# A change to a kernel

A Trainium2 kernel in raw Bass. Each change is traced through the code before it is run; then its result is given, and at the end why.

## The inputs

From the reference program:

~~~python
D_MODEL = 2048
BATCH = 1
SEQ = 256
DEPTH = 1
D_CONV = D_MODEL // 2
CONV_GROUPS = 16
CONV_WIDTH = 3
D_ATTN = D_MODEL - D_CONV
N_HEADS = 8
HEAD_DIM = D_ATTN // N_HEADS
D_MIX = D_CONV + D_ATTN
D_IN = 4 * D_CONV + 4 * D_ATTN
MOBA_BLOCK = 256
MOBA_TOPK = 3
Q_CHUNK = 64
EPS = 1e-6
CONV_WIDTH_2 = D_MODEL // 2
CONV_KERNEL = 31
SSM_WIDTH = D_MODEL // 2
SSM_GROUP = 16
SSM_GROUPS = SSM_WIDTH // SSM_GROUP
SSM_STATE = 64
N_BRANCHES = 2
IN_WIDTH = 2 * CONV_WIDTH_2 + SSM_WIDTH + N_BRANCHES * D_MODEL
PEER_HEADS = 8
PEER_KEYS = 128
PEER_EXPERTS = PEER_KEYS * PEER_KEYS
PEER_QDIM = 256
PEER_HALF = PEER_QDIM // 2
PEER_TOPK = 16
PEER_TOKEN_BLOCK = 128
RMS_EPS = 1e-6
LN_EPS = 1e-5
DT_MIN = 1e-3
DT_MAX = 1e-1
_drawn_inputs = setup_inputs
def setup_inputs(seed=0):
    out = dict(first_inputs(seed))
    for name, value in second_inputs(seed + 1).items():
        if name != "x":
            out[name + "_2"] = value
    return out
def setup_inputs(seed=0):
    import zlib
    import numpy as np
    out = dict(_drawn_inputs(seed))
    spreads = {}
    factors = {'norm_mix_2': 3.772,
     'b_gate_2': 26.162,
     'conv_b_dw_2': 13.373,
     'conv_ln_g_2': 13.105,
     'conv_ln_b_2': 24.348,
     'ssm_a_re_2': 64.0,
     'ssm_a_im_2': 19.653,
     'ssm_log_dt_2': 20.602,
     'ssm_b_re_2': 31.662,
     'ssm_b_im_2': 31.44,
     'ssm_c_re_2': 32.6,
     'ssm_c_im_2': 30.749,
     'norm_final_2': 20.167,
     'norm_ffn_2': 13.841}
    for name, (base, spread) in spreads.items():
        noise = np.random.default_rng([zlib.crc32(name.encode()), seed]).standard_normal(out[name].shape)
        drawn = base * np.exp(spread * noise) if base else spread * noise
        out[name] = __import__('jax').numpy.asarray(drawn.astype(out[name].dtype))
    for name, factor in factors.items():
        out[name] = (out[name] * factor).astype(out[name].dtype)
    return out
~~~

## The kernel

This version passes the check below. Parts that the changes do not touch are left out, as marked.

~~~python
from contextlib import ExitStack, contextmanager
import concourse.bass as bass
import concourse.mybir as mybir
F32 = mybir.dt.float32
F32R = mybir.dt.float32r
I32 = mybir.dt.int32
U32 = mybir.dt.uint32
BF16 = mybir.dt.bfloat16
ALU = mybir.AluOpType
ACT = mybir.ActivationFunctionType
AX_X = mybir.AxisListType.X
P = 128
T = 256
TT = T // P
# ... lines 15 to 17 left out
KH = HALF // P
# ... lines 19 to 25 left out
CHUNK = 16
CHUNKS = T // CHUNK
TAPS2 = 31
PEER_H, PEER_K, KEYS = 8, 16, 128
# ... lines 30 to 32 left out
PICKS = PEER_H * PEER_K
KU = 8
UG = D - KU * P
CV = 1024
VG = D - CV
CBANKS = CV // 512
PRELOADED = (2, 3, 4)
QUERY_RING = [t for t in range(16) if t not in PRELOADED]
RING = 3
U_AT = len(QUERY_RING)
PAIR_SLABS = KEYS // 2
V_AT = U_AT + PAIR_SLABS
QUARTERS, QKEYS = 4, KEYS // 4
CLAIM = PAIR_SLABS // QUARTERS
BASE_ROWS, EARLY_ROWS, MORE_ROWS = 6, 4, 2
ROWS = BASE_ROWS + EARLY_ROWS + MORE_ROWS
EARLY_COUNT = 100
LATE_ORDER = (0, 1, 10, 11, 2, 3, 4, 5)
def row_of(s):
    if s < EARLY_COUNT:
        return s % (BASE_ROWS + EARLY_ROWS)
    if s < TT * PICKS:
        return (s - EARLY_COUNT) % BASE_ROWS
    return LATE_ORDER[(s - TT * PICKS) % len(LATE_ORDER)]
ROW = [row_of(s) for s in range(2 * TT * PICKS)]
USES = [ROW[:s].count(ROW[s]) for s in range(len(ROW))]
U_USES = [ROW[:TT * PICKS].count(b) for b in range(ROWS)]
GROUP = 4
# ... lines 61 to 66 stand in the diff
NHIGH = 2
PSLOTS = 2
SQ = 4
TILE_IN = 0
TILE_OUT = TILE_IN + 64
TILE_IN2 = TILE_OUT + 16
TILE_GATE = TILE_IN2 + 24
TILE_CV = TILE_IN2 + 56
TILE_VG = TILE_CV + 16
TILE_OUT2 = TILE_VG + 32
TILE_WQ = TILE_OUT2 + 16
TILES = TILE_WQ + 16
PLAIN = 2
SPLIT_OUT = 64 - PLAIN
SPLIT_BRANCH = SPLIT_OUT + 15
SPLIT_GATE = SPLIT_BRANCH + 4 + 7
SPLIT_VG = SPLIT_GATE + 32
SPLIT_OUT2 = SPLIT_VG + 16
SPLIT_AT = 6
LOW_BY_DMA = (11, 13, 15, 17, 19, 21, 23)
BRANCH_SPLIT = (6, 7, 8, 9, *LOW_BY_DMA)
FIRST_BY_DMA = SPLIT_GATE - len(LOW_BY_DMA)
SPLIT_SLABS = [*range(PLAIN, 64), *range(65, 80), *(80 + t for t in BRANCH_SPLIT), *range(80 + 24, 80 + 56), *range(80 + 56 + 8, 80 + 56 + 8 + 32)]
SPLIT_TILES = [*range(TILE_IN + PLAIN, TILE_OUT), *range(TILE_OUT + 1, TILE_IN2), *(TILE_IN2 + t for t in BRANCH_SPLIT), *range(TILE_GATE, TILE_CV),
               *range(TILE_VG + 1, TILE_OUT2, 2), *range(TILE_OUT2, TILE_WQ)]
def lows_by_vector(i):
    return i + 1 if i < FIRST_BY_DMA else i + 1 - len(LOW_BY_DMA)
O_OUT, O_GATE, O_Z, O_OUT2 = KD, 2 * KD, 3 * KD, 3 * KD + KH
# ... lines 95 to 124 left out
class Chain:
    def __init__(self, eng, sem):
        self.eng, self.sem, self.n, self.base = eng, sem, 0, 0
    def step(self, ins):
        ins.then_inc(self.sem, 1)
        self.n += 1
    def wait(self, but=0):
        self.eng.wait_ge(self.sem, self.base + (self.n - but))
    def do(self, ins):
        self.step(ins)
# ... lines 135 to 137 left out
        before = self.n
# ... lines 139 to 143 left out
def build(nc, d):
    ctx = ExitStack()
    with ctx:
        def sb(name, shape, dt=F32):
            return ctx.enter_context(nc.sbuf_tensor(name, shape, dt))
        def sem(name):
            return ctx.enter_context(nc.semaphore(name))
# ... lines 151 to 154 left out
        with nc.sbuf_tensor("below_pairs", [P, NSLAB, SLAB], F32), nc.sbuf_tensor("pairs", [P, QUARTERS, T, QKEYS], F32) as pairs:
# ... lines 156 to 161 left out
        work = sb("work", [P, 8192])
        scan_ws = sb("scan_ws", [P, 3584])
# ... lines 164 to 167 left out
        ps = ctx.enter_context(nc.psum_tensor("ps", [P, 8, 512], F32))
        norm_ws, params = scan_ws[:, 0:2048], scan_ws[:, 3072:3584]
# ... lines 170 to 178 left out
        gained_u = work[:, 0:KU * T].rearrange("p (k t) -> p k t", k=KU)
        gained_g = slots[:, 24 + KU:24 + KD, :]
        ln_rstd = norm_ws[:, 256:512]
        skip_diag = norm_ws[:, 0:512].rearrange("p (a b) -> p a b", a=4)
# ... lines 183 to 188 left out
        sdev, rstd = norm_ws[:, 0:512], norm_ws[:, 512:1024]
        sq_acc = norm_ws[:, 256:512]
        sq = norm_ws[:, 1024:2048].rearrange("p (a b) -> p a b", a=SQ)
# ... lines 192 to 198 left out
        att_qk, att_v = work[:, 0:512], work[:, 512:768]
        att_vtok = work[:, 768:1024].rearrange("p (a b) -> p a b", a=2)
        att_s, att_p, att_pt = work[:, 1024:1408], work[:, 1408:1792], work[:, 1792:2176]
        b_nat = work[:, 2176:3200].rearrange("p (c r h) -> p c r h", c=2, r=PAIRS)
        mask = work[:, 3200:3584]
        b_diag = work[:, 4096:6144].rearrange("p (c r h) -> p c r h", c=2, r=PAIRS)
        xs = work[:, :].rearrange("p (j c r k) -> p j c r k", j=CHUNK, c=2, r=HPAIRS)
        h_tok = norm_ws[:, 0:TT * UG].rearrange("p (a b) -> p a b", a=TT)
        y_tok = norm_ws[:, 0:TT * VG].rearrange("p (a b) -> p a b", a=TT)
        ssm_raw = slots_f[:, 56 * T:56 * T + 3 * PAIRS].rearrange("p (a b) -> p a b", a=3)
        ssm_tmp = slots_f[:, 58 * T:58 * T + 10 * PAIRS].rearrange("p (a b) -> p a b", a=10)
        x_sq = work[:, 0:4 * T].rearrange("p (a b) -> p a b", a=4)
        bt = slots_f[:, 56 * T:64 * T].rearrange("p (c a b) -> p c a b", c=2, a=KH)
        ct = slots_f[:, 48 * T:56 * T].rearrange("p (c a b) -> p c a b", c=2, a=KH)
        subt = slots_f[:, SUBT0 * T:(SUBT0 + 8) * T].rearrange("p (a b) -> p a b", a=16)
        key_f = slots_f[:, KEYS0 * T:64 * T]
        key_s = key_f.rearrange("p (t a b) -> p t a b", t=TT, a=16)
        w_q_early = [work[:, 2048 * (n + 1):2048 * (n + 2)] for n in range(len(PRELOADED))]
        tk = x_f[:, 0:2048]
        tk_s, tk_if = tk[:, 0:256], tk[:, 256:512]
        tk_iu = tk[:, 512:768].bitcast(U32)
        tk_cand, tk_best = tk[:, 768:1024], tk[:, 1024:1152]
        tk_pos, tk_hi, tk_lo = (tk[:, 1152 + 128 * n:1280 + 128 * n].bitcast(U32) for n in range(3))
        tk_hif, tk_lof = (tk[:, 1536 + 128 * n:1664 + 128 * n] for n in range(2))
        onehot = x_f[:, 2048:3072]
        first_key, second_key = x_f[:, 3072:3328], x_f[:, 3328:3584]
        second_half = x_f[:, 3584:3840].bitcast(BF16)[:, 0:TT * PICKS]
        keep = w_raw[:, NSLAB - 1, :]
        picks = keep[:, 0:256].bitcast(U32)
        gates, dots, pick_w = keep[:, 256:512], keep[:, 512:768], keep[:, 768:1024]
        first_t, second_t = keep[:, 1024:1280], keep[:, 1280:1536]
        whole_t, weight_t = keep[:, 1536:1792], keep[:, 1792:2048]
        iota_key = lam_f[:, :, :].rearrange("p a b -> p (a b)")
        iota16 = iota_key[:, 0:PEER_K]
# ... lines 233 to 239 stand in the diff
        y_out = pairs_f[:, 8192:12288].rearrange("p (t n) -> p t n", t=TT)
        out_junk = pairs_f[:, 12288:16384]
        rows = [work[:, 2048 + 1024 * n:3072 + 1024 * n] for n in range(BASE_ROWS)] \
            + [slots_f[:, n * T:n * T + 1024] for n in (24, 28, 40, 44)] + [work[:, 1024 * n:1024 * n + 1024] for n in range(MORE_ROWS)]
        ps_p = ps[:, 0:PSLOTS, 0:T]
        ps_w = ps[:, 0:PSLOTS, :].rearrange("p a (c t) -> p a c t", c=2)
        ps_m = ps[:, 2:4, :]
        ps_n, ps_s, ps_pt, ps_o = ps[:, 4, :], ps[:, 5, 0:384], ps[:, 6, 0:384], ps[:, 7, 0:T]
        ps_v = ps[:, 0:TT * CBANKS, :].rearrange("p (t c) n -> p t c n", t=TT)
        ps_bu = [ps[:, bank, :] for bank in (4, 5, 6, 7)]
        ps_turn, ps_keys = ps[:, 4, :], ps[:, 5, :]
        ps_x = ps[:, 4:8, :].rearrange("p (t c) n -> p t (c n)", t=TT)
        x_in = [sem(f"x_in{g}") for g in range(4)]
        raw_landed = [sem(f"raw_landed{b}") for b in range(NSLAB)]
        params_in, ssm_in, b_in, c_in, subk_in = (sem(n) for n in ("params_in", "ssm_in", "b_in", "c_in", "subk_in"))
        gain_turned, gain_spread, gain_ready = sem("gain_turned"), sem("gain_spread"), sem("gain_ready")
        consts_ready, mask_ready, c_signed = sem("consts_ready"), sem("mask_ready"), sem("c_signed")
        consts_set, mask_set = sem("consts_set"), sem("mask_set")
        eps_ready = sem("eps_ready")
        x_paired, x_squared = sem("x_paired"), sem("x_squared")
        gained = sem("gained")
        proj_done, proj_freed = sem("proj_done"), sem("proj_freed")
        w_high_ready, w_low_ready, minus_high = sem("w_high_ready"), sem("w_low_ready"), sem("minus_high")
        low_landed = [sem(f"low_landed{n}") for n in range(NHIGH)]
        o_high_ready, o_low_ready = sem("o_high_ready"), sem("o_low_ready")
        misc_done, misc_freed = sem("misc_done"), sem("misc_freed")
        bu_done, bu_freed, cy_done, skip_ready = sem("bu_done"), sem("bu_freed"), sem("cy_done"), sem("skip_ready")
        squared, sq_summed, acc_summed = sem("squared"), sem("sq_summed"), sem("acc_summed")
        rooted, rstd_ready, h_scaled = sem("rooted"), sem("rstd_ready"), sem("h_scaled")
        dve_step = sem("dve_step")
        bdiag_ready, powers_ready = sem("bdiag_ready"), sem("powers_ready")
        head_squared, head_summed, qk_ready, v_copied, v_turned, v_ready = (
            sem(n) for n in ("head_squared", "head_summed", "qk_ready", "v_copied", "v_turned", "v_ready"))
        scores_done, nmax_ready, exp_ready, probs_ready, probs_turned, pt_ready, out_done, out_ready = (
            sem(n) for n in ("scores_done", "nmax_ready", "exp_ready", "probs_ready", "probs_turned", "pt_ready",
                             "out_done", "out_ready"))
        half_read, zc_silu = sem("half_read"), sem("zc_silu")
        za_silu, yconv_raw, y_final = sem("za_silu"), sem("yconv_raw"), sem("y_final")
        scanned, z_ready, conv_done, centred, ln_scaled, conv_act = (
            sem(n) for n in ("scanned", "z_ready", "conv_done", "centred", "ln_scaled", "conv_act"))
        val_gated, merged = sem("val_gated"), sem("merged")
        first_done, first_out, first_scored, first_keys = (sem(n) for n in ("first_done", "first_out", "first_scored", "first_keys"))
        q_landed = [sem(f"q_landed{n}") for n in range(len(PRELOADED))]
        picks_ready, best_ready, best_exp = sem("picks_ready"), sem("best_ready"), sem("best_exp")
        iota_ready, keys_ready = sem("iota_ready"), sem("keys_ready")
        x_kept, x_back_in = sem("x_kept"), sem("x_back_in")
        tail_landed = [sem(f"tail_landed{n}") for n in range(RING)]
# ... lines 287 to 292 stand in the diff
            sem(n) for n in ("whole_turned", "dots_ready", "gelu_ready", "w_ready", "w_turned"))
        pair_ready, pair_done, pair_copied = sem("pair_ready"), sem("pair_done"), sem("pair_copied")
        gathered = [sem(f"gathered{n}") for n in range(ROWS)]
        row_free = [sem(f"row_free{n}") for n in range(ROWS)]
        block_done, x_turned, x_added = sem("block_done"), sem("x_turned"), sem("x_added")
        y_ready, out_squared, out_added, out_rooted, normed, stored = (
            sem(n) for n in ("y_ready", "out_squared", "out_added", "out_rooted", "normed", "stored"))
        def freed(n):
            return n + PSLOTS
        M_B = 0
        M_TOK, M_S = [M_B + 4, M_B + 5], []
        TOKENS = [(t, g) for t in range(TT) for g in range(KU // 4, 4)]
        def tokens_after(n):
            return (2, 3) if n == 3 else ()
        for n in range(16):
            for u in tokens_after(n):
                M_TOK.append(M_B + 4 + len(M_TOK) + len(M_S))
            if n in SCORE_AFTER:
                M_S.append(M_B + 4 + len(M_TOK) + len(M_S))
        block = ctx.enter_context(nc.Block())
        @block.sync
        def _(sp):
            for g in range(4):
                sp.dma_start(x_t[:, 4 * g:4 * g + 4, :], d["x"][:, 4 * g:4 * g + 4, :]).then_inc(x_in[g], 16)
            w_in, w_out, w_in2, w_val, w_gate, w_cv, w_out2, w_q = (d[n] for n in (
                "w_in", "w_out", "w_in_2", "ssm_w_val_2", "ssm_w_gate_2", "conv_w_out_2", "w_out_2", "peer_w_q_2"))
            def load(w, slab, last_tile):
                at = len(slab_ends)
                if at >= NSLAB:
# ... lines 322 to 389 left out
        def _(pool):
# ... lines 391 to 394 left out
                                    pattern=[[-1, P]], channel_multiplier=1).then_inc(consts_ready, 1)
            nc.gpsimd.memset(mask, 0.0).then_inc(mask_set, 1)
            pool.wait_ge(mask_set, 1)
            for lo in (0, 2 * P):
                nc.gpsimd.affine_select(out=mask[:, lo:lo + P], in_=mask[:, lo:lo + P], compare_op=ALU.is_ge,
                                        fill=-3.0e38, base=0, pattern=[[-1, P]],
                                        channel_multiplier=1).then_inc(mask_ready, 1)
            for n, t in enumerate(LOW_BY_DMA):
                i = FIRST_BY_DMA + n
                kind, m = BRANCH[t]
                pool.wait_ge(minus_high, n + 1)
                nc.gpsimd.dma_start(w_high[:, i % NHIGH, :], d["w_in_2"][BRANCH_SLAB[kind] + m],
                                    accum_op=ALU.add).then_inc(low_landed[i % NHIGH], 16)
            pool.wait_ge(merged, KD)
            nc.gpsimd.iota(iota_key, pattern=[[1, KEYS]], base=0, channel_multiplier=0,
                           allow_small_or_imprecise_dtypes=True).then_inc(iota_ready, 1)
            nc.gpsimd.iota(minus_key, pattern=[[0, 1]], base=0, channel_multiplier=-1,
                           allow_small_or_imprecise_dtypes=True).then_inc(iota_ready, 1)
            nc.gpsimd.memset(one_c, 1.0).then_inc(iota_ready, 1)
            part_of = {first * PEER_K: n + 1 for n, (first, last) in enumerate(HEAD_PARTS)} \
                | {PICKS + first * PEER_K: len(HEAD_PARTS) + n + 1 for n, (first, last) in enumerate(LATE_PARTS)}
            for g in range(TT * PICKS):
                if g in part_of:
                    pool.wait_ge(picks_ready, part_of[g])
                b = ROW[g]
                if USES[g] > 0:
                    pool.wait_ge(row_free[b], USES[g])
                elif b < BASE_ROWS:
                    pool.wait_ge(proj_done, TILE_WQ + PRELOADED[b // 2] + 1)
# ... lines 424 to 429 stand in the diff
                if USES[s] > 0:
                    pool.wait_ge(row_free[b], USES[s])
                if g < len(LATE_ORDER):
                    if b >= BASE_ROWS:
                        pool.wait_ge(u_done, PAIR_SLABS)
                    elif b in (2, 3):
                        pool.wait_ge(chosen, TT * GROUPS_T)
                    elif b in (4, 5):
                        pool.wait_ge(pair_done, TT * GROUPS_T)
                nc.gpsimd.indirect_dma_start(
                    rows[b], None, d["peer_v_rows"], bass.IndirectOffsetOnAxis(ap=picks[:, g:g + 1], axis=0),
                ).then_inc(gathered[b], 16)
        @block.tensor
        def _(pe):
            slabs = []
            def tile(tile0, t, operand, order=None, ready=None, between=None):
                kts = operand.shape[1]
                per = SLAB // kts // P
                n = t % per
                if n == 0:
                    pe.wait_ge(raw_landed[len(slabs) % NSLAB], 16 * (len(slabs) // NSLAB + 1))
                    slabs.append(tile0 + t)
                w = w_raw[:, (len(slabs) - 1) % NSLAB, :].rearrange("p (k n) -> p k n", k=kts)[:, :, n * P:(n + 1) * P]
                pe.wait_ge(proj_freed, tile0 + t + 1)
                order = list(range(kts)) if order is None else order
                for k in order:
                    if ready is not None:
                        pe.wait_ge(*ready(k))
                    mm = nc.tensor.matmul(ps_p[:, t % PSLOTS, :], w[:, k, :], operand[:, k, :], start=(k == order[0]),
# ... lines 459 to 461 left out
                mm.then_inc(proj_done, 1)
            def split_product(i, sub=0, kts=KD, order=None, ready=None, place=lambda k: k):
# ... lines 464 to 484 left out
                for k in order:
                    mm = nc.tensor.matmul(out, low[:, k, :], o_high[:, place(k), :], start=False, stop=(k == order[-1]))
                mm.then_inc(proj_done, 1)
            def wide_product(i, order=None, ready=None, place=lambda k: k):
# ... lines 489 to 501 left out
                for k in order:
                    mm = nc.tensor.matmul(out[:, 1, :], low[:, k, :], o_high[:, place(k), :], start=False, stop=(k == order[-1]))
                mm.then_inc(proj_done, 1)
            def out_product(t, order, ready):
# ... lines 506 to 509 left out
                for k in order:
                    pe.wait_ge(y_final, ready(k))
                    src = HC0 + k if k < KH else Q0 + k - KH
                    mm = nc.tensor.matmul(ps_p[:, t % PSLOTS, :], w[:, k, :], slot(src), start=(k == order[0]), stop=(k == order[-1]))
                mm.then_inc(proj_done, 1)
            def wide_pair(i, early, ready, place):
# ... lines 516 to 530 left out
                for j, (t, high, low, out) in enumerate(parts):
                    pe.wait_ge(w_low_ready, lows_by_vector(i + j))
                    for k in range(KD):
                        mm = nc.tensor.matmul(out[:, 1, :], low[:, k, :], o_high[:, place(k), :], start=False, stop=(k == KD - 1))
                    mm.then_inc(proj_done, 1)
# ... lines 536 to 553 left out
            for n in [*range(0, 8, 2), *range(8, KD)]:
                if n < 8:
                    pe.wait_ge(x_paired, n // 2 + 1)
                elif n < 12:
# ... lines 558 to 567 left out
            for head in range(HEADS):
# ... lines 569 to 572 left out
                nc.tensor.matmul(ps_n, ones[:, :], norm_ws[:, 1024:1536], start=True, stop=True).then_inc(head_summed, 1)
# ... lines 574 to 595 left out
            for t in range(8):
                wide_product(split_in(56 + t))
                for n in range(4):
                    if t < 2:
                        sum_square(4 * t + n, KH, 16, 10)
                    elif t in (4, 5):
# ... lines 602 to 619 left out
            def ssm_inputs(a):
# ... lines 621 to 623 left out
                for c in range(2):
                    for j in range(4):
                        if c == 0 and a > 0:
                            pe.wait_ge(bu_freed, 4 * (a - 1) + j + 1)
                        mm = nc.tensor.matmul(ps_bu[j][:, c * T:(c + 1) * T], bt[32 * j:32 * j + 32, c, a, :],
                                              slot(SSM0 + a)[32 * j:32 * j + 32, :], start=True, stop=True)
                mm.then_inc(bu_done, 1)
            def ssm_outputs(half):
                pe.wait_ge(scanned, half + 1)
                pe.wait_ge(c_signed, 1)
                for n in range(4):
# ... lines 635 to 638 left out
                    for c in range(2):
                        for j in range(4):
                            mm = nc.tensor.matmul(ps_bu[n][32 * j:32 * j + 32, 0:T].rearrange("p (j k) -> p j k", j=CHUNK), ct[:, c, a, 32 * j:32 * j + 32],
                                                  xs[:, :, c, 4 * n + j, :], start=False, stop=(c == 1), skip_group_check=True)
                    mm.then_inc(cy_done, 1)
            pe.wait_ge(misc_freed, M_B + 4)
            first = BRANCH.index(("ssm", 0)) + 1
            for t in range(len(BRANCH)):
                if t in BRANCH_SPLIT:
                    split_product(SPLIT_BRANCH + BRANCH_SPLIT.index(t), ready=(lambda k: O_GATE + k + 1) if t == SPLIT_AT else None)
                elif t == 0:
# ... lines 650 to 654 left out
            for t in range(32):
# ... lines 656 to 659 left out
                elif SSM_IN <= t < SSM_IN + 4:
                    ssm_inputs(t - SSM_IN + 4)
                elif t == LN_MEAN:
# ... lines 663 to 665 left out
                    for n in range(KH):
                        mm = nc.tensor.matmul(ps_n[:, 0:T], ones[:, :], slot(CONV0 + n), start=(n == 0), stop=(n == KH - 1))
                    mm.then_inc(centred, 1)
                elif t == LN_VAR:
# ... lines 670 to 685 left out
            def sum_tokens():
                pe.wait_ge(rooted, 14)
                pe.wait_ge(sq_summed, 56 + KD)
                for t in range(TT):
                    mm = nc.tensor.matmul(ps_n[:, 8 * t:8 * t + 8], sq_acc[:, t * P:(t + 1) * P], ones[:, 0:8], start=True, stop=True)
                mm.then_inc(acc_summed, 1)
            def score(bank, h, t):
                for c in range(2):
                    mm = nc.tensor.matmul(bank[:, (2 * t + c) * P:(2 * t + c + 1) * P],
                                          slot(2 * h + c)[:, t * P:(t + 1) * P], subt[:, 2 * h + c, :], start=True, stop=True)
                return mm
# ... lines 697 to 711 left out
            def query_tile(n):
                w = query_slab(n)
                pe.wait_ge(proj_freed, TILE_WQ + n + 1)
                for k in range(KD):
                    mm = nc.tensor.matmul(ps_p[:, n % PSLOTS, :], w[:, k, :], gained_q(k), start=(k == 0), stop=(k == KD - 1))
                mm.then_inc(proj_done, 1)
            def first_head(t, n):
# ... lines 719 to 722 left out
                for k in range(KD):
                    if n == t == 0:
                        pe.wait_ge(gained, 2 * KD + k + 1)
                    mm = nc.tensor.matmul(ps_p[:, n % PSLOTS, cols], w[:, k, :], gained_q(k)[:, cols], start=(k == 0), stop=(k == KD - 1))
                mm.then_inc(first_done if t == 0 else proj_done, 1)
# ... lines 728 to 733 left out
            def turn_keys(t):
                pe.wait_ge(second_ready, t + 1)
                if t > 0:
                    pe.wait_ge(keys_copied, t)
                cols = slice(t * PICKS, (t + 1) * PICKS)
                nc.tensor.transpose(ps_keys[:, 0:P], first_key[:, cols], ident[:, :])
                nc.tensor.transpose(ps_keys[:, P:2 * P], second_key[:, cols], ident[:, :]).then_inc(keys_turned, 1)
            def pair_tiles(s):
                n = U_AT + s
                pe.wait_ge(tail_landed[n % RING], 16 * (n // RING + 1))
                if s > 1:
                    pe.wait_ge(u_evicted, s - 1)
                w = w_raw[:, n % RING, 0:2 * KU * P].rearrange("p (h k n) -> p h k n", h=2, k=KU)
                for h in range(2):
                    for k in range(KU):
                        mm = nc.tensor.matmul(ps[:, 6 + s % 2, h * T:(h + 1) * T], w[:, h, k, :], gained_u[:, k, :], start=(k == 0),
                                              stop=(k == KU - 1))
                mm.then_inc(u_done, 1)
            def choose(g):
                c = g // 2
                if g % 2 == 0:
                    pe.wait_ge(hot_ready, c + 1)
                if g >= 4:
                    pe.wait_ge(chosen_summed, g - 3)
                for a in range(GROUP):
                    tok = GROUP * g + a
                    mm = nc.tensor.matmul(ps[:, g % 4, a * P:(a + 1) * P], turned_hot[:, c % 2, tok % CHUNK_T, :], pairs[:, :, tok, :],
                                          start=True, stop=True)
                mm.then_inc(chosen, 1)
            def turn_whole(t):
                pe.wait_ge(chosen_summed, GROUPS_T * (t + 1))
                nc.tensor.transpose(ps_turn[:, t * P:(t + 1) * P], whole_t[:, t * P:(t + 1) * P], ident[:, :]).then_inc(whole_turned, 1)
            def turn_weights(t):
                pe.wait_ge(w_ready, t + 1)
# ... lines 768 to 777 stand in the diff
                n = V_AT + i // 2
                w = w_raw[:, n % RING, 0:2 * CV].rearrange("p (h n) -> p h n", h=2)
                for c in range(CBANKS):
                    mm = nc.tensor.matmul(ps_v[:, t, c, :], pairs[:, i // QKEYS, t * P:(t + 1) * P, i % QKEYS], w[:, i % 2, c * 512:(c + 1) * 512],
                                          start=(i == 0), stop=(i == KEYS - 1), skip_group_check=True)
                return mm
            def value_landed(s):
                n = V_AT + s
                pe.wait_ge(tail_landed[n % RING], 16 * (n // RING + 1))
            def spread_gain():
                pe.wait_ge(gain_turned, KD)
                for c in range(4):
                    nc.tensor.matmul(ps[:, 4 + c, :], ones[:, :], gain_diag[:, c * 512:(c + 1) * 512], start=True,
                                     stop=True).then_inc(gain_spread, 1)
            def residual_tokens(t):
                pe.wait_ge(x_back_in, 16)
                for k in range(CV // P):
                    nc.tensor.matmul(ps_v[:, t, k // 4, (k % 4) * P:(k % 4 + 1) * P], x_back[:, k, t * P:(t + 1) * P], ident[:, :],
                                     start=False, stop=False, skip_group_check=True)
                pe.wait_ge(gain_ready, 4)
                for k in range(VG // P):
                    tr = nc.tensor.transpose(ps_x[:, t, k * P:(k + 1) * P], x_back[:, CV // P + k, t * P:(t + 1) * P], ident[:, :])
                tr.then_inc(x_turned, 1)
            first_head(0, 0)
            sum_tokens()
            first_head(0, 1)
            for u in range(2):
                tokens(u)
            pe.wait_ge(first_out, 2)
            pe.wait_ge(subk_in, 16)
            score(ps[:, 5, :], 0, 0).then_inc(first_scored, 1)
# ... lines 809 to 823 left out
            for g in range(GROUPS_T + 1):
                choose(g)
            turn_whole(0)
            for g in range(GROUPS_T + 1, GROUPS_T + AHEAD - 1):
                choose(g)
            turn_weights(0)
            choose(GROUPS_T + AHEAD - 1)
            for g in range(GROUPS_T):
                if g == GROUPS_T - HELD + 1:
                    turn_whole(1)
                elif g == GROUPS_T - 2:
                    turn_weights(1)
                place(g)
                if g + AHEAD < GROUPS_T:
                    choose(GROUPS_T + g + AHEAD)
            for g in range(GROUPS_T, TT * GROUPS_T):
                place(g)
            pe.wait_ge(pair_copied, TT * GROUPS_T)
            for s in range(PAIR_SLABS - DRAIN_SLABS):
                if s == CLAIM + 4:
                    spread_gain()
                elif s in (CLAIM + 8, CLAIM + 10):
                    residual_tokens((s - CLAIM - 8) // 2)
                value_landed(s)
                for h in range(2):
                    for t in range(TT):
                        mm = value_tile(2 * s + h, t)
                mm.then_inc(v_done, 1)
            for t in range(TT):
                for s in range(PAIR_SLABS - DRAIN_SLABS, PAIR_SLABS):
                    if t == 0:
                        value_landed(s)
                    for h in range(2):
                        mm = value_tile(2 * s + h, t)
                mm.then_inc(block_done, 1)
        @block.scalar
        def _(act):
# ... lines 861 to 951 left out
            for t in range(8):
                if t == 4:
                    act.wait_ge(yconv_raw, 1)
                for n in range(4):
                    if t < 2:
                        square(4 * t + n, 16, slot(Q0 + 4 * t + n))
                    elif t in (4, 5):
# ... lines 959 to 967 left out
                elif t == 2:
                    nc.scalar.activation(slot(ZA0, KH), slot(ZA0, KH), ACT.Silu).then_inc(za_silu, 1)
                elif t == 5:
# ... lines 971 to 973 left out
            for k in range(KD):
# ... lines 975 to 977 left out
                elif k >= KH:
# ... lines 979 to 994 left out
            def ssm_matrices(n):
# ... lines 996 to 1000 left out
                elif n == 12:
# ... lines 1002 to 1025 left out
            for t, (kind, n) in enumerate(BRANCH):
# ... lines 1027 to 1034 left out
                elif t in (SPLIT_AT, SPLIT_AT + 1):
# ... lines 1036 to 1046 left out
            for t in range(32):
# ... lines 1048 to 1053 left out
                elif t == SSM_OUT + 1:
                    for a in range(4):
                        ssm_gelu(a)
                elif t == LN_MEAN:
                    act.wait_ge(centred, 1)
                    nc.scalar.activation(sdev[:, 0:T], ps_n[:, 0:T], ACT.Copy, scale=1.0 / HALF).then_inc(rooted, 1)
                elif t == LN_SQUARE:
# ... lines 1061 to 1063 left out
                elif t == LN_VAR:
                    root(14, 56, HALF, ln_eps_c)
                elif t == LN_OUT:
# ... lines 1067 to 1070 left out
            for t in range(16):
# ... lines 1072 to 1074 left out
                elif t < 8:
                    skip_matrix(t)
                elif t in (11, 13):
# ... lines 1078 to 1123 left out
            token_scaled(keys_of(0, 0), ps[:, 5, 0:2 * KEYS], 0).then_inc(first_keys, 1)
# ... lines 1125 to 1140 left out
            def keys_out(t):
                cols = slice(t * PICKS, (t + 1) * PICKS)
                act.wait_ge(keys_turned, t + 1)
                act_copy(first_t[:, cols], ps_keys[:, 0:P])
                act_copy(second_t[:, cols], ps_keys[:, P:2 * P]).then_inc(keys_copied, 1)
            def spread_second(c):
                src = d["second_kept"].rearrange("t p n -> (t p n)")[c * CHUNK_T * P:(c + 1) * CHUNK_T * P]
                act.dma_start(spread[:, c % 2, :], src.unsqueeze(0).broadcast_to([P, CHUNK_T * P])).then_inc(spread_in[c % 2], 16)
# ... lines 1149 to 1158 left out
            def pair_out(g):
                act.wait_ge(pair_done, g + 1)
                act_copy(pairs[:, :, GROUP * g:GROUP * (g + 1), :].rearrange("p q t i -> p t q i"),
                         ps[:, 6 + g % 2, :].rearrange("p (t q i) -> p t q i", t=GROUP, q=QUARTERS)).then_inc(pair_copied, 1)
# ... lines 1163 to 1167 left out
            for s in range(PAIR_SLABS):
                if s == 20:
                    softmax_exp(0)
                elif s == 28:
                    keys_out(0)
                elif s == 2 * CLAIM:
                    for b in range(BASE_ROWS, BASE_ROWS + EARLY_ROWS):
                        act.wait_ge(row_free[b], U_USES[b])
                elif s == 44:
                    softmax_exp(1)
                elif s == 45:
                    keys_out(1)
                elif s == 3 * CLAIM:
# ... lines 1181 to 1183 left out
                elif s == PAIR_SLABS - 2:
                    for b in (2, 3):
                        act.wait_ge(row_free[b], U_USES[b])
# ... lines 1187 to 1190 left out
                act_copy(pairs[:, q, :, i:i + 2].rearrange("p t i -> p i t"), ps[:, 6 + s % 2, :].rearrange("p (i t) -> p i t", i=2)).then_inc(u_evicted, 1)
            chunks = GROUPS_T // 2
# ... lines 1193 to 1197 left out
            for g in range(GROUPS_T):
                if g == GROUPS_T - HELD + 1:
# ... lines 1200 to 1204 left out
            for g in range(GROUPS_T, TT * GROUPS_T):
# ... lines 1206 to 1210 left out
            for c in range(4):
                act.wait_ge(gain_spread, c + 1)
                act_copy(gain_b[:, c * 512:(c + 1) * 512], ps[:, 4 + c, :]).then_inc(gain_ready, 1)
# ... lines 1214 to 1227 left out
        def _(dve):
# ... lines 1229 to 1338 left out
            scal(t0, t1, 1.0, None, ALU.is_equal, ALU.bypass)
            stt(t0, t1, 3.0, t0, ALU.is_equal, ALU.add)
# ... lines 1341 to 1351 left out
            scal(t2, t1, 1.0, None, ALU.is_equal, ALU.bypass)
            stt(t2, t1, 2.0, t2, ALU.is_equal, ALU.add)
# ... lines 1354 to 1378 left out
            while n < CHUNK:
                re, im = powers[:, 0, 0:n, :], powers[:, 1, 0:n, :]
                by_re, by_im = (powers[:, c, n - 1, :].unsqueeze(1).broadcast_to([P, n, PAIRS]) for c in range(2))
# ... lines 1382 to 1392 left out
            f_re, f_im = (lam_f[:, 2 + c, :].unsqueeze(2).broadcast_to([P, PAIRS, GCH]) for c in range(2))
            pw3 = att_qk.rearrange("p (a b) -> p a b", b=GCH)
            pw4 = work[:, 1024:1536].rearrange("p (a b) -> p a b", b=GCH)
# ... lines 1396 to 1406 left out
            def conv_tap(tap):
                lag = 2 - tap
                for n in range(KH):
                    w = params[:, C_CONV + tap * KH + n:C_CONV + tap * KH + n + 1]
                    u, y = slot(CG0 + n), slot(HC0 + n)
                    if lag == 0:
                        ins = v.tensor_scalar(y, u, w, None, ALU.mult)
                    else:
                        ins = v.scalar_tensor_tensor(out=y[:, lag:T], in0=u[:, 0:T - lag], scalar=w, in1=y[:, lag:T],
                                                     op0=ALU.mult, op1=ALU.add)
                    own.step(ins)
                own.wait()
            dve.wait_ge(mask_ready, 2)
            for head in range(HEADS):
# ... lines 1421 to 1447 left out
                elif head == HEADS - 1:
# ... lines 1449 to 1487 left out
            def add_residual(tile0, split0, q0):
                for n in range(KD + 2):
# ... lines 1490 to 1498 left out
                    elif n > 3:
# ... lines 1500 to 1512 left out
            prod = [norm_ws[:, 1024 + 512 * n:1536 + 512 * n] for n in range(2)]
            def scan(half):
                dve.wait_ge(bu_freed, 16 * (half + 1))
                pairs = slice(HPAIRS * half, HPAIRS * half + HPAIRS)
                def rotate(here, source, j, width):
                    by_re, by_im = (prod[n][:, 0:2 * HPAIRS * width].rearrange("p (c r k) -> p c r k", c=2, r=HPAIRS) for n in range(2))
                    part = lambda c: source[:, c].unsqueeze(1).broadcast_to([P, 2, HPAIRS, width])
                    power = lambda table: table[:, :, j, pairs].unsqueeze(3).broadcast_to([P, 2, HPAIRS, width])
# ... lines 1521 to 1558 left out
            def centre():
                dve.wait_ge(rooted, 13)
                acc = slots[:, CONV0:CONV0 + KH, :]
                own.do(v.tensor_tensor(acc, acc, sdev[:, 0:T].unsqueeze(1).broadcast_to([P, KH, T]), ALU.subtract))
# ... lines 1563 to 1576 left out
            def beside_scan(j):
                if j == 5:
                    centre()
                elif j == 10:
                    scale_conv()
                elif j in LOW_STEPS:
# ... lines 1583 to 1641 left out
            def head_picks(t, h):
# ... lines 1643 to 1651 left out
                own.do(v.tensor_tensor(tk_cand.rearrange("p (a b) -> p a b", a=16),
                                       s4[:, h, 0, :].unsqueeze(2).broadcast_to([P, 16, 16]),
                                       s4[:, h, 1, :].unsqueeze(1).broadcast_to([P, 16, 16]), ALU.add))
                best16([tk_cand], [tk_best[:, h * 16:(h + 1) * 16]], [tk_pos[:, h * 16:(h + 1) * 16]])
            def experts(t, first, last):
# ... lines 1657 to 1669 left out
                for c, (pos, e) in enumerate(((tk_hif, e1), (tk_lof, e2))):
                    own.do(v.tensor_tensor(hot, pos[:, at].unsqueeze(2).broadcast_to([P, n, 16]),
                                           iota16.unsqueeze(1).broadcast_to([P, n, 16]), ALU.is_equal))
                    own.do(v.tensor_tensor(hot4, hot4, i4[:, :, c, :].unsqueeze(2).broadcast_to([P, last - first, PEER_K, 16]), ALU.mult))
                    own.do(v.tensor_reduce(e, hot, AX_X, ALU.add))
                ids = picks[:, t * P + first * PEER_K:t * P + last * PEER_K]
                ins = v.scalar_tensor_tensor(out=ids, in0=e1, scalar=float(KEYS), in1=e2, op0=ALU.mult, op1=ALU.add)
                ins.then_inc(picks_ready, 1)
            def less_best(t):
# ... lines 1679 to 1683 left out
                v.tensor_tensor(g, best, best[:, :, 0:1].broadcast_to([P, PEER_H, PEER_K]), ALU.subtract).then_inc(best_ready, 1)
            def softmax(t):
# ... lines 1686 to 1689 left out
                own.do(v.tensor_tensor(g, g, head_rs.unsqueeze(2).broadcast_to([P, PEER_H, PEER_K]), ALU.mult))
            def dot_row(g):
                b = ROW[g]
                dve.wait_ge(gathered[b], 16 * (USES[g] + 1))
                v.scalar_tensor_tensor(out=rows[b], in0=rows[b], scalar=1.0, in1=h_tok[:, g // PICKS, :], op0=ALU.mult,
                                       op1=ALU.mult, accum_out=dots[:, g:g + 1]).then_inc(row_free[b], 1)
            def choose(g):
                dve.wait_ge(chosen, g + 1)
                for a in range(GROUP):
                    tok = GROUP * g + a
                    picked = ps[:, g % 4, a * P:(a + 1) * P]
                    ins = v.scalar_tensor_tensor(out=picked, in0=iota_key, scalar=first_t[:, tok:tok + 1], in1=picked, op0=ALU.is_equal,
                                                 op1=ALU.mult, accum_out=whole_t[:, tok:tok + 1])
                ins.then_inc(chosen_summed, 1)
            def sum_dots(t):
                cols = slice(t * PICKS, (t + 1) * PICKS)
                dve.wait_ge(whole_turned, t + 1)
                v.scalar_tensor_tensor(out=dots[:, cols], in0=ps_turn[:, t * P:(t + 1) * P], scalar=token_rs[:, t:t + 1], in1=dots[:, cols],
                                       op0=ALU.mult, op1=ALU.add).then_inc(dots_ready, 1)
            def weigh(t):
                cols = slice(t * PICKS, (t + 1) * PICKS)
                dve.wait_ge(gelu_ready, t + 1)
                v.tensor_tensor(pick_w[:, cols], pick_w[:, cols], gates[:, cols], ALU.mult).then_inc(w_ready, 1)
            def weights_out(t):
                dve.wait_ge(w_turned, t + 1)
                own.do(v.tensor_copy(weight_t[:, t * P:(t + 1) * P], ps_turn[:, 2 * P + t * P:2 * P + (t + 1) * P]))
            def place(g):
                if g > 1:
# ... lines 1718 to 1726 stand in the diff
                dve.wait_ge(gathered[b], 16 * (USES[s] + 1))
                if g % PICKS == 0:
                    v.tensor_scalar(y_tok[:, t, :], rows[b], pick_w[:, g:g + 1], None, ALU.mult).then_inc(row_free[b], 1)
                else:
                    v.scalar_tensor_tensor(out=y_tok[:, t, :], in0=rows[b], scalar=pick_w[:, g:g + 1], in1=y_tok[:, t, :],
                                           op0=ALU.mult, op1=ALU.add).then_inc(row_free[b], 1)
                dve.wait_ge(row_free[b], USES[s] + 1)
            def add_residual_rows(t):
                dve.wait_ge(x_turned, t + 1)
                v.tensor_tensor(y_tok[:, t, :], y_tok[:, t, :], ps_x[:, t, 0:VG], ALU.add).then_inc(y_ready, 1)
            def finish(t):
                dve.wait_ge(out_squared, TT + CBANKS * (t + 1))
                v.tensor_reduce(out_ss[:, t:t + 1], out_cols[:, t, 0:CBANKS + 1], AX_X, ALU.add).then_inc(out_added, 1)
                dve.wait_ge(out_rooted, t + 1)
                own.do(v.reciprocal(out_rs[:, t:t + 1], out_sd[:, t:t + 1]))
                dve.wait_ge(gain_ready, 4)
                for part in range(4):
                    cols = slice(part * 512, (part + 1) * 512)
                    src = ps_v[:, t, part, :] if part < CBANKS else y_tok[:, t, part * 512 - CV:part * 512 - CV + 512]
                    v.scalar_tensor_tensor(out=y_out[:, t, cols], in0=src, scalar=out_rs[:, t:t + 1],
                                           in1=gain_b[:, cols], op0=ALU.mult, op1=ALU.mult).then_inc(normed, 1)
            def row_dots(first, last):
                for g in range(first, last):
                    dot_row(g)
            head_picks(0, 0)
            experts(0, 0, 1)
            dve.wait_ge(misc_freed, M_TOK[1] + 1)
            row_dots(0, 7)
# ... lines 1755 to 1776 left out
            less_best(1)
            dve.wait_ge(misc_freed, M_TOK[3] + 1)
            row_dots(108, 160)
            softmax(0)
            row_dots(160, 240)
            softmax(1)
            row_dots(240, TT * PICKS)
            dve.wait_ge(keys_copied, TT)
            for g in range(TT * PICKS - len(set(ROW[TT * PICKS - BASE_ROWS:TT * PICKS])), TT * PICKS):
                dve.wait_ge(row_free[ROW[g]], U_USES[ROW[g]])
            for g in range(GROUPS_T + 1):
                choose(g)
            sum_dots(0)
            for g in range(GROUPS_T + 1, GROUPS_T + 3):
                choose(g)
            weigh(0)
            for g in range(GROUPS_T + 3, GROUPS_T + AHEAD - 1):
                choose(g)
            weights_out(0)
            choose(GROUPS_T + AHEAD - 1)
            for g in range(GROUPS_T):
                if g == GROUPS_T - HELD + 1:
                    sum_dots(1)
                elif g == GROUPS_T - 3:
                    weigh(1)
                elif g == GROUPS_T - 1:
                    weights_out(1)
                place(g)
                if g > 0 and g - 1 + AHEAD < GROUPS_T:
                    choose(GROUPS_T + g - 1 + AHEAD)
            for g in range(GROUPS_T, TT * GROUPS_T):
                place(g)
            for g in range(TT * PICKS):
                add_row(g)
                if g == PICKS + 64:
                    add_residual_rows(0)
                    dve.wait_ge(y_ready, 1)
            add_residual_rows(1)
            dve.wait_ge(y_ready, 2)
            for t in range(TT):
                finish(t)
_DIRECT = ["w_in", "w_out", "w_in_2", "conv_w_out_2", "ssm_w_val_2", "ssm_w_gate_2", "w_out_2", "peer_w_q_2"]
_IN_SLABS = ("w_in", "w_out", "w_in_2", "conv_w_out_2", "ssm_w_val_2", "ssm_w_gate_2", "w_out_2", "peer_w_q_2")
def in_slabs(w):
    kts = w.shape[0] // P
    n = SLAB // kts
    return w.reshape(kts, P, w.shape[1] // n, n).transpose(2, 1, 0, 3).reshape(-1, P, SLAB)
def table_parts(u, v):
    u_dense = u[:, 0:KU * P].reshape(PAIR_SLABS, 2, P, KU, P).transpose(0, 4, 1, 3, 2).reshape(PAIR_SLABS, P, 2 * KU * P)
    v_dense = v[:, 0:CV].reshape(PAIR_SLABS, 2, P, CV).transpose(0, 2, 1, 3).reshape(PAIR_SLABS, P, 2 * CV)
    return {"peer_u_dense": u_dense, "peer_v_dense": v_dense, "peer_u_rows": u[:, KU * P:], "peer_v_rows": v[:, CV:]}
def by_partition(a):
    return a.reshape(-1, P).T
def turned(inputs, np):
    params = np.zeros((P, 512), np.float32)
    columns = {C_NORM: "norm_gain", C_MIX: "norm_mix_2", C_FFN: "norm_ffn_2", C_COUT: "conv_out_gain", C_AOUT: "attn_out_gain",
               C_CONV: "conv_w", C_QG: "q_norm_gain", C_KG: "k_norm_gain", C_GATE: "b_gate_2", C_CB: "conv_b_dw_2",
               C_LNG: "conv_ln_g_2", C_LNB: "conv_ln_b_2", C_SKIP: "ssm_d_2", C_TAP: "conv_w_dw_2"}
    for c, name in columns.items():
        a = by_partition(inputs[name][0])
        params[:, c:c + a.shape[1]] = a
    params[:, C_FINAL:C_FINAL + KD] = by_partition(inputs["norm_final_2"])
    def states(a):
        return a.reshape(PAIRS, 2 * STATE).T
    log_dt = np.broadcast_to(inputs["ssm_log_dt_2"][0][:, None], (GROUPS, STATE))
# ... lines 1842 to 1869 left out
~~~

## The check

Each version is built for the chip and then run in the instruction-level simulator with its race detector on. The run must end, and the outputs must be finite and agree with the reference within bounds. A version can fail by a data race, a semaphore race, a deadlock, NaN or inf, wrong values, a read of memory that it has not written, or a refusal by the build. The simulator fills memory that was never written with NaN and refuses most reads of bytes that still belong to an earlier tile.

## Change 1, to the kernel above

~~~diff
--- before.py
+++ after.py
@@ -61,6 +61,7 @@
 GROUPS_T = P // GROUP
 CHUNK_T = 8
 AHEAD, HELD = 6, 6
+POOLED = GROUPS_T - 5
 DRAIN_SLABS = 3
 SLAB = 2048
 NSLAB = 4
@@ -233,7 +234,8 @@
         spread = scan_ws[:, 2048:3072].bitcast(BF16).rearrange("p (a b) -> p a b", a=2)
         turned_hot = work[:, 4096:6144].rearrange("p (a t n) -> p a t n", a=2, n=P)
         first_hot = work[:, 6144:7168].rearrange("p (a t n) -> p a t n", a=2, n=P)
-        second_hot = work[:, 7168:8192].rearrange("p (a t n) -> p a t n", a=2, n=P)
+        second_hot = [work[:, 7168 + 512 * n:7680 + 512 * n].rearrange("p (t n) -> p t n", n=P) for n in range(2)] \
+            + [norm_ws[:, 0:512].rearrange("p (t n) -> p t n", n=P)]
         pairs_f = pairs[:, :, :, :].rearrange("p q t i -> p (q t i)")
         x_back = pairs_f[:, 0:4096].rearrange("p (k t) -> p k t", k=KD)
         gain_diag, gain_b = pairs_f[:, 4096:6144], pairs_f[:, 6144:8192]
@@ -287,6 +289,7 @@
         u_done, u_evicted, v_done = sem("u_done"), sem("u_evicted"), sem("v_done")
         second_ready, second_kept, keys_turned, keys_copied = sem("second_ready"), sem("second_kept"), sem("keys_turned"), sem("keys_copied")
         spread_in = [sem(f"spread_in{n}") for n in range(2)]
+        second_hot_ready = sem("second_hot_ready")
         spread_abs, hot_ready = sem("spread_abs"), sem("hot_ready")
         chosen, chosen_summed = sem("chosen"), sem("chosen_summed")
         whole_turned, dots_ready, gelu_ready, w_ready, w_turned = (
@@ -424,6 +427,19 @@
                 nc.gpsimd.indirect_dma_start(
                     rows[b], None, d["peer_u_rows"], bass.IndirectOffsetOnAxis(ap=picks[:, g:g + 1], axis=0),
                 ).then_inc(gathered[b], 16)
+            pool.wait_ge(keys_copied, 1)
+            for g in range(POOLED):
+                if g < 2:
+                    pool.wait_ge(row_free[5], U_USES[5])
+                elif g == 2:
+                    pool.wait_ge(chosen_summed, 1)
+                else:
+                    pool.wait_ge(pair_done, g - 2)
+                    pool.wait_ge(pair_ready, g - 1)
+                for a in range(GROUP):
+                    tok = GROUP * g + a
+                    ins = nc.gpsimd.tensor_scalar(second_hot[g % 3][:, a, :], iota_key, second_t[:, tok:tok + 1], None, ALU.is_equal)
+                ins.then_inc(second_hot_ready, 1)
             for g in range(TT * PICKS):
                 s = TT * PICKS + g
                 b = ROW[s]
@@ -768,10 +784,12 @@
                 nc.tensor.transpose(ps_turn[:, 2 * P + t * P:2 * P + (t + 1) * P], pick_w[:, t * PICKS:(t + 1) * PICKS], ident[:, :]).then_inc(w_turned, 1)
             def place(g):
                 pe.wait_ge(pair_ready, g + 1)
+                if g < POOLED:
+                    pe.wait_ge(second_hot_ready, g + 1)
                 if g > 1:
                     pe.wait_ge(pair_copied, g - 1)
                 for a in range(GROUP):
-                    mm = nc.tensor.matmul(ps[:, 6 + g % 2, a * P:(a + 1) * P], second_hot[:, g % 2, a, :], first_hot[:, g % 2, a, :],
+                    mm = nc.tensor.matmul(ps[:, 6 + g % 2, a * P:(a + 1) * P], second_hot[g % 3][:, a, :], first_hot[:, g % 2, a, :],
                                           start=True, stop=True)
                 mm.then_inc(pair_done, 1)
             def value_tile(i, t):
@@ -1718,9 +1736,12 @@
                     dve.wait_ge(pair_done, g - 1)
                 for a in range(GROUP):
                     tok = GROUP * g + a
-                    v.tensor_scalar(first_hot[:, g % 2, a, :], iota_key, first_t[:, tok:tok + 1], weight_t[:, tok:tok + 1], ALU.is_equal, ALU.mult)
-                    ins = v.tensor_scalar(second_hot[:, g % 2, a, :], iota_key, second_t[:, tok:tok + 1], None, ALU.is_equal)
-                ins.then_inc(pair_ready, 1)
+                    ins = v.tensor_scalar(first_hot[:, g % 2, a, :], iota_key, first_t[:, tok:tok + 1], weight_t[:, tok:tok + 1], ALU.is_equal, ALU.mult)
+                if g < POOLED:
+                    ins.then_inc(pair_ready, 1)
+                else:
+                    v.tensor_tensor(second_hot[g % 3], iota_key.unsqueeze(1).broadcast_to([P, GROUP, P]),
+                                    second_t[:, GROUP * g:GROUP * (g + 1)].unsqueeze(2).broadcast_to([P, GROUP, P]), ALU.is_equal).then_inc(pair_ready, 1)
             def add_row(g):
                 s = TT * PICKS + g
                 b, t = ROW[s], g // PICKS
~~~

### Trace

1. Hunks in order.
- `POOLED = GROUPS_T - 5`: GROUPS_T = 128/4 = 32, so POOLED = 27.
- `second_hot` goes from two slots in work[7168:8192] to three [P, 4, 128] slots: work[7168:7680], work[7680:8192] and norm_ws[0:512].
- A new semaphore `second_hot_ready`.
- The Pool stream gains 27 groups of four `tensor_scalar`, between the u gathers and the v gathers.
- PE `place` waits on `second_hot_ready` for g < 27 and reads `second_hot[g % 3]`.
- Vector `place` writes only `first_hot` for g < 27. For g >= 27 it adds one `tensor_tensor` into `second_hot[g % 3]`.

2. Overlaps of the slots. `rows[5]` is work[2048+5120 : 3072+5120] = work[7168:8192], so slots 0 and 1 are row 5. `norm_ws` is scan_ws[0:2048]. With UG = VG = 1024, both `h_tok` and `y_tok` are norm_ws[0:2048]. Slot 2 is therefore h_tok[:, 0, 0:512] early and y_tok[:, 0, 0:512] later. `spread` starts at scan_ws 2048 and stays clear.

3. Can Pool g = 0, 1 overwrite row 5 while it is in use? The wait is `row_free[5] >= U_USES[5]`. Row 5 is used 10 times for s < 100 and 156/6 = 26 times after, so 36. All 36 gathers are issued by Pool beforehand, and each `dot_row` increments once. The wait means every u reader of row 5 is done.

4. Can Pool g = 2 overwrite `h_tok` while a dot reads it? It waits `chosen_summed >= 1`, set by Vector's `choose(0)`. Before that, Vector waits `keys_copied >= 2` and the final row_free counts of rows 0 to 5. Rows 6 to 9 were last read at s = 96..99. Their count is awaited by ACT at s == 2*CLAIM = 32, ahead of `keys_out(1)` at s == 45, which gives the second `keys_copied`. So all the dots lie before the write.

5. Pool operands. `second_t` columns run up to 4*27 - 1 = 107, inside t = 0, and `keys_copied >= 1` follows ACT's copy of them. All operands are in SBUF. `iota_key` is Pool's own write; each core reads the partitions it wrote. Also, Pool waits `picks_ready`, which comes from Vector's `experts`, a reader of `iota16`; Vector's own wait on iota_ready is among left-out lines.

6. Reuse of the three slots on the Pool side. At g = 3, `pair_done >= 1` means place(0), the last reader of slot 0, is done. At g = 14, `pair_done >= 12` means place(11) is done, slot 2. At g = 26, `pair_done >= 24` covers place(23). In general g - 2 covers place(g - 3), which is the requirement.

7. Handover at g = 27: Vector writes slot 0, last read by place(24). Vector's wait `pair_done >= g - 1` = 26 covers places 0..25. PE's place(24) itself waited `second_hot_ready >= 25`, so Pool's write is covered as well. For g = 28..63 the same wait covers place(g - 2) and hence place(g - 3).

8. Can the streams block each other? Pool g needs `pair_ready >= g - 1`, that is Vector place(g-2), which needs PE place(g-4), which needs Pool groups up to g-4. All of these are earlier. Vector does not need a v gather before the `add_row` loop. Pool's g = 2 needs choose(0), which precedes place. PE `place(g)` waits `pair_copied >= g-1` from ACT, whose needs are unchanged. No cycle appears. Delayed v gathers into rows 0, 1, 10, 11 cost only time.

9. Vector's increments. For g < 27, `ins` is the fourth first_hot write. For g >= 27 the increment sits on the later `tensor_tensor`, after the first_hot writes on a strict FIFO engine. Shapes are all [P, 4, 128], both broadcasts included; iota along n, `second_t` along t, matching the slot. Values match the removed `is_equal`.

10. End of slot 2's life. After place(63), Vector enters `for g in range(TT * PICKS): add_row(g)`. `add_row(0)` has g % PICKS == 0 and writes all of y_tok[:, 0, :] = norm_ws[0:1024], which includes slot 2. Who last reads slot 2? 62 % 3 = 2, so PE's place(62) takes `second_hot[2]` as its stationary operand, and its last matmul brings `pair_done` to 63. Does Vector wait for 63?

11. Vector's last `pair_done` wait is in place(63): `dve.wait_ge(pair_done, g - 1)` = 62, which covers places 0..61 only. The lines of `add_row` are all printed: s, b, t, then `dve.wait_ge(gathered[b], 16 * (USES[s] + 1))`. For s = 256, b = LATE_ORDER[0] = 0.

12. Does gathered[0] bring the order in indirectly? Pool's gather for g = 0 waits `row_free[0]` at its u count. The `g < len(LATE_ORDER)` branch adds a wait only for b >= 6, for 2 and 3, and for 4 and 5; b = 0 gets none. Pool's new waits reach `pair_done >= 24` at most. The `pair_done >= 64` wait applies to rows 4 and 5, the seventh and eighth gathers, and comes after g = 0's gather in Pool's stream. No path leads from place(62) to add_row(0).

13. Does timing close it? Vector runs its place(63) writes meanwhile, and PE may finish first, but place(62) also waits `pair_copied >= 61` from ACT, so PE can be held while Vector proceeds. Nothing orders the read and the write. Formerly the second_hot slots lay in row 5, whose refill waits `pair_done >= 64`, so `y_tok` had no PE reader. The move to norm_ws brings the new hazard.

14. Weighing: slot rotation, Pool's start waits, the handover and liveness close. The open pair is PE place(62) reading norm_ws[0:512] against Vector add_row(0) writing it. It exists on every schedule as an unordered pair, so the race detector should report it. The forecast is a data race, with wrong values only as a secondary possibility.

Verdict before the run: it fails with a data race (chance of passing: 7 in 100).

### Result

The version failed with a data race.

~~~text
RaceCondition: Single-core race (core 0)
WRITE(scan_ws) without proper synchronization with prior op WRITE(scan_ws) which is DVE instruction #2529, but this WRITE is only synchronized with DVE instructions through #2524.
Prior Instruction I-19635 : DVE TensorTensor out=[dt.float32@scan_ws_set:[[3584, 128], [1, 512]]] in=[dt.float32@lam_f_set:[[128, 128], [0, 4], [1, 128]], dt.float32@weight_raw_set+7672:[[8192, 128], [1, 4], [0, 128]]] op=AluOpType.is_equal  update:S[pair_ready]++1
Current Instruction I-19643 : DVE TensorScalarPtr wait:S[gathered0]>=592 out=[dt.float32@scan_ws_set:[[3584, 128], [1, 1024]]] in=[dt.float32@work_set+2048:[[8192, 128], [1, 1024]], dt.float32@weight_raw_set+6912:[[8192, 128], [1, 1]]] op0=AluOpType.mult reverse0=False op1=AluOpType.bypass reverse1=False apply_transpose=False is_tensor_scalar_addr=False is_scalar_tensor_tensor=False is_tensor_tensor_scan=False negate_second_output=False  update:S[row_free0]++1
~~~

## Trying a fix

Steps 10 to 12 found it. DVE #2529 is place(62)'s `tensor_tensor` into slot 2; #2524 is place(61)'s, covered by `pair_done` 62; gathered0 at 592 adds nothing. Vector must wait for `pair_done` 63, which covers both that write and PE's read, before `add_row(0)`.

~~~diff
--- before.py
+++ after.py
@@ -1828,4 +1828,5 @@
             for g in range(GROUPS_T, TT * GROUPS_T):
                 place(g)
+            dve.wait_ge(pair_done, TT * GROUPS_T - 1)
             for g in range(TT * PICKS):
                 add_row(g)
~~~

`pair_done` 63 comes from PE place(62), which itself waited for `pair_ready` 63, so the Vector write and the PE read both precede `add_row(0)`. The 64th increment follows in PE order and is harmless. The wait cannot block: PE and ACT need only Vector work issued earlier. The later half of `y_tok` holds no slot. A fault hidden behind this one, in the v phase, is the remaining risk and looks small. Chance of passing: 91 in 100.

The patched version passed the check.

The run confirms that a wait for `pair_done` 63 before `add_row(0)` is enough; the patched version was not run on a chip. The patch cures the fault and gives up only the overlap of `add_row(0)` with PE's place(62). A wait in Pool's stream before its first v gather would also serve, at the price of holding that gather. The forecast's "cannot block" rested in part on left-out ACT lines; the run ended.

## Why change 1 failed

The message supplies the deciding rule: a same-engine overwrite on VectorE needs synchronization. For the two Vector writes alone, the Trainium skill's PSUM page gives VectorE a strict FIFO queue. Its VectorE page describes a pipeline flush between operations that is no fence for data visibility, and the stale case measured on that page is a read after a write. PE's read of the slot is a separate matter: a chip can feed PE overwritten one-hots (not run). Before the change the `second_hot` slots lay in row 5, whose first v gather waits for `pair_done` 64; `norm_ws` held no slot.

The trace in hindsight. Steps 10 to 12 decided it and hold. The trace named the PE read against `add_row(0)`; the message names the Vector write of the same slot against it. Both come from the one missing wait, and the patched version removes both. The counts recomputed hold: 27 Pool groups, 36 uses of row 5, `pair_done >= 24` at g = 26. Step 5 left Vector's own wait on `iota_ready` to left-out lines. The patched version drew no complaint about the slot rotation, the handover at g = 27 or liveness; that settles nothing about a chip.

To carry over. When a rotating operand slot is moved into a buffer that a later phase overwrites, check that the first overwrite waits for the last use of that slot, counting both its reader on another engine and its own engine's last write, since the loop's lagging wait stops short of the final trips.
